# Attention key and value spill regrouped from single heads to head pairs: DRAM layout, on-chip tiles, load ring, and the score and weighing reads

A Trainium2 kernel in raw Bass, reviewed for correctness before it was run.

## The reference

~~~python
import math
import jax, jax.numpy as jnp
from jax import lax
import numpy as np
D_MODEL = 1024
BATCH = 1
SEQ = 1024
DEPTH = 1
MEM_LEN = 256
MLA_HEADS = 8
QK_NOPE_DIM = 64
QK_ROPE_DIM = 32
V_HEAD_DIM = 64
Q_LORA_RANK = 384
KV_LORA_RANK = 256
MLA_OUT = MLA_HEADS * V_HEAD_DIM
CONV_GROUPS = 8
CONV_DIM = 512
CONV_WIDTH = 3
GROUP_DIM = 64
MIX_WIDTH = MLA_OUT + CONV_DIM
IN_PROJ_COLS = Q_LORA_RANK + KV_LORA_RANK + QK_ROPE_DIM + 3 * CONV_DIM
ROPE_THETA = 10000.0
Q_BLOCK = 128
X_HEADS = 4
X_HEAD_DIM = D_MODEL // X_HEADS
PEER_HEADS = 8
PEER_KEYS = 128
PEER_EXPERTS = PEER_KEYS * PEER_KEYS
PEER_QDIM = 128
PEER_TOPK = 16
PEER_BLOCK = 128
EPS = 1e-6
kernel_name = 'hybrid_mla_shortconv_memxattn_peer'
def rmsnorm(t, g):
    tf = t.astype(jnp.float32)
    tf = tf * lax.rsqrt(jnp.mean(tf * tf, axis=-1, keepdims=True) + EPS)
    return (tf * g.astype(jnp.float32)).astype(t.dtype)
def rope_tables(positions, dim, dtype):
    inv = ROPE_THETA ** (-jnp.arange(0, dim, 2, dtype=jnp.float32) / dim)
    ang = positions.astype(jnp.float32)[..., None] * inv
    return jnp.cos(ang).astype(dtype), jnp.sin(ang).astype(dtype)
def apply_rope(t, cos, sin):
    half = t.shape[-1] // 2
    t1, t2 = t[..., :half], t[..., half:]
    return jnp.concatenate([t1 * cos - t2 * sin, t2 * cos + t1 * sin], axis=-1)
def mla_branch(c_q, c_kv, k_rope_raw, cos, sin, g_q, w_uq, g_kv, w_ukv):
    B, S, _ = c_q.shape
    q = (rmsnorm(c_q, g_q) @ w_uq).reshape(B, S, MLA_HEADS, QK_NOPE_DIM + QK_ROPE_DIM)
    q_nope = q[..., :QK_NOPE_DIM]
    q_rope = apply_rope(q[..., QK_NOPE_DIM:], cos[:, :, None, :], sin[:, :, None, :])
    kv = (rmsnorm(c_kv, g_kv) @ w_ukv).reshape(B, S, MLA_HEADS, QK_NOPE_DIM + V_HEAD_DIM)
    k_nope = kv[..., :QK_NOPE_DIM]
    v = kv[..., QK_NOPE_DIM:]
    k_rope = apply_rope(k_rope_raw, cos, sin)
    scale = 1.0 / math.sqrt(QK_NOPE_DIM + QK_ROPE_DIM)
    kpos = jnp.arange(S)
    def block(i):
        start = i * Q_BLOCK
        qn = lax.dynamic_slice_in_dim(q_nope, start, Q_BLOCK, axis=1)
        qr = lax.dynamic_slice_in_dim(q_rope, start, Q_BLOCK, axis=1)
        s = (jnp.einsum('bqhd,bkhd->bhqk', qn, k_nope)
             + jnp.einsum('bqhd,bkd->bhqk', qr, k_rope)).astype(jnp.float32) * scale
        qpos = start + jnp.arange(Q_BLOCK)
        mask = kpos[None, :] <= qpos[:, None]
        s = jnp.where(mask[None, None], s, -jnp.inf)
        p = jax.nn.softmax(s, axis=-1).astype(v.dtype)
        return jnp.einsum('bhqk,bkhd->bqhd', p, v)
    o = lax.map(block, jnp.arange(S // Q_BLOCK))
    return jnp.transpose(o, (1, 0, 2, 3, 4)).reshape(B, S, MLA_OUT)
def short_conv_branch(gate_b, gate_c, hx, conv_w):
    z = gate_c * hx
    zc = lax.conv_general_dilated(
        z, conv_w[:, None, :].astype(z.dtype), window_strides=(1,),
        padding=[(CONV_WIDTH - 1, 0)], dimension_numbers=('NWC', 'WIO', 'NWC'),
        feature_group_count=CONV_DIM)
    return gate_b * zc
def mixer_block(xn, cos, sin, w_in, g_q, w_uq, g_kv, w_ukv, conv_w, g_out, w_o):
    B, S, _ = xn.shape
    proj = xn @ w_in
    o1 = Q_LORA_RANK
    o2 = o1 + KV_LORA_RANK
    o3 = o2 + QK_ROPE_DIM
    o4 = o3 + CONV_DIM
    o5 = o4 + CONV_DIM
    y_mla = mla_branch(proj[..., :o1], proj[..., o1:o2], proj[..., o2:o3],
                       cos, sin, g_q, w_uq, g_kv, w_ukv)
    y_conv = short_conv_branch(proj[..., o3:o4], proj[..., o4:o5], proj[..., o5:], conv_w)
    y = jnp.concatenate([y_mla, y_conv], axis=-1).reshape(B, S, MIX_WIDTH // GROUP_DIM, GROUP_DIM)
    y = rmsnorm(y, g_out.reshape(MIX_WIDTH // GROUP_DIM, GROUP_DIM)).reshape(B, S, MIX_WIDTH)
    return y @ w_o
def memory_xattn(hn, memn, w_xq, w_xkv, w_xo):
    B, S, D = hn.shape
    M = memn.shape[1]
    q = (hn @ w_xq).reshape(B, S, X_HEADS, X_HEAD_DIM)
    kv = (memn @ w_xkv).reshape(B, M, 2, X_HEADS, X_HEAD_DIM)
    k, v = kv[:, :, 0], kv[:, :, 1]
    s = jnp.einsum('bshd,bmhd->bhsm', q, k).astype(jnp.float32) / math.sqrt(X_HEAD_DIM)
    p = jax.nn.softmax(s, axis=-1).astype(v.dtype)
    o = jnp.einsum('bhsm,bmhd->bshd', p, v).reshape(B, S, D)
    return o @ w_xo
def peer_ffn(hn, w_pq, sub_keys, u_experts, v_experts):
    B, S, D = hn.shape
    T = B * S
    xt = hn.reshape(T, D)
    q = (xt @ w_pq).reshape(T, PEER_HEADS, 2, PEER_QDIM // 2)
    s = jnp.einsum('thcd,hcnd->thcn', q, sub_keys).astype(jnp.float32)
    s_top, i_top = lax.top_k(s, PEER_TOPK)
    cand_s = (s_top[:, :, 0, :, None] + s_top[:, :, 1, None, :]).reshape(T, PEER_HEADS, PEER_TOPK * PEER_TOPK)
    cand_i = (i_top[:, :, 0, :, None] * PEER_KEYS + i_top[:, :, 1, None, :]).reshape(T, PEER_HEADS, PEER_TOPK * PEER_TOPK)
    best_s, best_pos = lax.top_k(cand_s, PEER_TOPK)
    experts = jnp.take_along_axis(cand_i, best_pos, axis=-1)
    gates = jax.nn.softmax(best_s, axis=-1).astype(hn.dtype)
    nb = T // PEER_BLOCK
    def block(args):
        xb, eb, gb = args
        u_sel = jnp.take(u_experts, eb, axis=0)
        a = jax.nn.gelu(jnp.einsum('td,thkd->thk', xb, u_sel)) * gb
        v_sel = jnp.take(v_experts, eb, axis=0)
        return jnp.einsum('thk,thkd->td', a, v_sel)
    out = lax.map(block, (xt.reshape(nb, PEER_BLOCK, D),
                          experts.reshape(nb, PEER_BLOCK, PEER_HEADS, PEER_TOPK),
                          gates.reshape(nb, PEER_BLOCK, PEER_HEADS, PEER_TOPK)))
    return out.reshape(B, S, D)
def setup_inputs(seed: int = 0) -> dict:
    key = jax.random.key(seed)
    ks = iter(jax.random.split(key, 32))
    f32 = jnp.float32
    def nrm(shape, scale):
        return jax.random.normal(next(ks), shape, f32) * scale
    def gain(shape):
        return 1.0 + 0.02 * jax.random.normal(next(ks), shape, f32)
    L = DEPTH
    x = jax.random.normal(next(ks), (BATCH, SEQ, D_MODEL), f32)
    mem = jax.random.normal(next(ks), (BATCH, MEM_LEN, D_MODEL), f32)
    offs = jax.random.randint(next(ks), (BATCH, 1), 0, 1024, dtype=jnp.int32)
    positions = offs + jnp.arange(SEQ, dtype=jnp.int32)[None, :]
    return {
        'x': x,
        'mem': mem,
        'positions': positions,
        'g_mix': gain((L, D_MODEL)),
        'w_in': nrm((L, D_MODEL, IN_PROJ_COLS), D_MODEL ** -0.5),
        'g_q': gain((L, Q_LORA_RANK)),
        'w_uq': nrm((L, Q_LORA_RANK, MLA_HEADS * (QK_NOPE_DIM + QK_ROPE_DIM)), Q_LORA_RANK ** -0.5),
        'g_kv': gain((L, KV_LORA_RANK)),
        'w_ukv': nrm((L, KV_LORA_RANK, MLA_HEADS * (QK_NOPE_DIM + V_HEAD_DIM)), KV_LORA_RANK ** -0.5),
        'conv_w': nrm((L, CONV_WIDTH, CONV_DIM), CONV_WIDTH ** -0.5),
        'g_out': gain((L, MIX_WIDTH)),
        'w_o': nrm((L, MIX_WIDTH, D_MODEL), MIX_WIDTH ** -0.5),
        'g_x': gain((L, D_MODEL)),
        'g_mem': gain((L, D_MODEL)),
        'w_xq': nrm((L, D_MODEL, D_MODEL), D_MODEL ** -0.5),
        'w_xkv': nrm((L, D_MODEL, 2 * D_MODEL), D_MODEL ** -0.5),
        'w_xo': nrm((L, D_MODEL, D_MODEL), D_MODEL ** -0.5),
        'g_ffn': gain((L, D_MODEL)),
        'w_pq': nrm((L, D_MODEL, PEER_HEADS * PEER_QDIM), D_MODEL ** -0.5),
        'sub_keys': nrm((L, PEER_HEADS, 2, PEER_KEYS, PEER_QDIM // 2), (PEER_QDIM // 2) ** -0.5),
        'u_experts': nrm((L, PEER_EXPERTS, D_MODEL), D_MODEL ** -0.5),
        'v_experts': nrm((L, PEER_EXPERTS, D_MODEL), PEER_HEADS ** -0.5),
        'g_final': gain((D_MODEL,)),
    }
def reference(x, mem, positions, g_mix, w_in, g_q, w_uq, g_kv, w_ukv, conv_w, g_out, w_o,
              g_x, g_mem, w_xq, w_xkv, w_xo, g_ffn, w_pq, sub_keys, u_experts, v_experts, g_final):
    cos, sin = rope_tables(positions, QK_ROPE_DIM, x.dtype)
    h = x
    for l in range(DEPTH):
        h = h + mixer_block(rmsnorm(h, g_mix[l]), cos, sin, w_in[l], g_q[l], w_uq[l],
                            g_kv[l], w_ukv[l], conv_w[l], g_out[l], w_o[l])
        h = h + memory_xattn(rmsnorm(h, g_x[l]), rmsnorm(mem, g_mem[l]),
                             w_xq[l], w_xkv[l], w_xo[l])
        h = h + peer_ffn(rmsnorm(h, g_ffn[l]), w_pq[l], sub_keys[l], u_experts[l], v_experts[l])
    return rmsnorm(h, g_final)
_drawn_inputs = setup_inputs
def setup_inputs(seed=0):
    import zlib
    import numpy as np
    out = dict(_drawn_inputs(seed))
    spreads = {}
    factors = {'g_q': 3.173, 'g_out': 2.716, 'g_x': 8.0, 'g_mem': 8.0, 'g_ffn': 22.886, 'g_final': 7.96}
    for name, (base, spread) in spreads.items():
        noise = np.random.default_rng([zlib.crc32(name.encode()), seed]).standard_normal(out[name].shape)
        drawn = base * np.exp(spread * noise) if base else spread * noise
        out[name] = __import__('jax').numpy.asarray(drawn.astype(out[name].dtype))
    for name, factor in factors.items():
        out[name] = (out[name] * factor).astype(out[name].dtype)
    return out
~~~

## The kernel before

This version passed the check below.

Parts that the change does not touch are left out, as marked.

~~~python
import math
from contextlib import ExitStack
import concourse.bass as bass
from concourse import mybir
F32 = mybir.dt.float32
BF16 = mybir.dt.bfloat16
U32 = mybir.dt.uint32
I32 = mybir.dt.int32
ALU = mybir.AluOpType
ACT = mybir.ActivationFunctionType
AX_X = mybir.AxisListType.X
P = 128
SEQ = 1024
D = 1024
KT = D // P
BLOCKS = SEQ // P
MEM = 256
HEADS = 8
NOPE, ROPE, VDIM = 64, 32, 64
HALF = ROPE // 2
QK = NOPE + ROPE
QRANK, KVRANK = 384, 256
QT, KVT = QRANK // P, KVRANK // P
LT = QT + KVT
CONV = 512
TAPS = 3
GROUPS, GDIM = 16, 64
XHEADS, XDIM = 4, 256
PHEADS, PKEYS, PDIM = 8, 128, 64
TOPK = 16
EXPERTS = PHEADS * TOPK
EPS = 1e-6
NEG = -1e30
LOWEST = -3e38
ROUNDER = 1.5 * 2 ** 23
TURN_PARTS = (6.28125, 0.0019350051879882812, 2 * math.pi - 6.28125 - 0.0019350051879882812)
PI_BELOW = 3.1415925
HALFC = 512
HB = 2
NG = BLOCKS // HB
GT = HB * P
HH = HB * HEADS
WRING = 4
HSLOTS = 3
WCHUNK = 2048
RING = 6
RECTS = [(0, 1, 16), (1, 1, 8), (2, 2, 5), (4, 4, 3), (8, 8, 1)]
CAND = sum(ni * nj for _, ni, nj in RECTS)
PAIRS = SEQ * TOPK * PHEADS // P // 2
BLOCK_PAIRS = EXPERTS // 2
RR = 8
OWN, ROWS_A_TURN = 3, 4
DIAGS = 4
HHALF = PHEADS // 2
LEAD = 16
PARTS = [(0, 0, 1), (0, 1, 1), (0, 2, 2), (0, 4, 4)] + [(b, hd, HHALF) for b in range(1, BLOCKS) for hd in (0, HHALF)]
PART_AT = {(b * EXPERTS + hd * TOPK) // 2: n for n, (b, hd, _) in enumerate(PARTS)}
PARTS_BEFORE = [sum(first < b for first, *_ in PARTS) for b in range(BLOCKS + 1)]
ROOM = {"x": 3, "xT": 1, "c": 3, "kr": 1, "gc": 3, "hx": 3, "gb": 3, "q": 1, "kv": 1, "qT": 1, "head": 1, "oT": 1,
        "wo": 3, "hT": 2, "ca": 3, "pT": 2, "cb": 3, "nT": 2, "pq": 3, "ps": 1}
FEWER = {"x": 3, "gc": 1, "hx": 1, "gb": 1, "wo": 1, "pT": 1, "nT": 2, "oT": 1, "ps": 1}
FIRST_UNITS = 6
ROOMS = [dict((stage, FIRST_UNITS // 2 if stage == "pq" else 0) for stage in ROOM)] + [dict((stage, n - (FEWER.get(stage, 0) if g == 1 else 0)) for stage, n in ROOM.items()) for g in range(1, NG)]
STAGES = [("x", 1), ("xT", 2 * HB), ("c", 3), ("kr", 1), ("gc", 2), ("hx", 2), ("gb", 2), ("q", 2 * HB), ("kv", 2 * HB),
          ("qT", 2 * HB), ("head", HH + 4), ("oT", HB), ("wo", 2 * HB), ("hT", 1), ("ca", 2 * HB), ("pT", 1), ("cb", 2 * HB),
          ("nT", 1), ("pq", 4), ("ps", 2 * HB)]
HALVED = ("head", "wo", "pT", "cb", "nT", "pq", "ps")
# ... lines 68 to 76 left out
HALVED_PAIRS = halved_pairs()
ROWS = SEQ * EXPERTS // P
OWNED = [n % ROWS_A_TURN < OWN and not (n // 2 in HALVED_PAIRS and n % 2) for n in range(ROWS)]
OWN_BEFORE = [sum(OWNED[:n]) for n in range(ROWS + 1)]
ADDED_BEFORE = [n - OWN_BEFORE[n] for n in range(ROWS + 1)]
POOL_CONSTS = 23
LATENTS = [(0, 2), (2, 1), (3, 2)]
G_MIX, G_Q, G_KV, G_OUT, G_X, G_MEM = 0, KT, KT + QT, KT + QT + KVT, 2 * KT + QT + KVT, 3 * KT + QT + KVT
G_COLS = 4 * KT + QT + KVT
def block_chunks(w):
    return ([(w["w_cq"], c, 4 * QRANK) for c in range(2)]
            + [(w["w_ckvr"], c, 4 * (KVRANK + ROPE)) for c in range(2)]
            + [(w["w_conv"], c, WCHUNK) for c in range(6)]
            + [(w["w_uq"], c, QT * QRANK) for c in range(2)]
            + [(w["w_ukv"], 0, KVT * D)]
            + [("heads", n, 0) for n in range(HSLOTS)]
            + [(w["w_o"], c, WCHUNK) for c in range(4)]
            + [(w["cross_a"], c, WCHUNK) for c in range(4)]
            + [(w["cross_b"], c, WCHUNK) for c in range(4)]
            + [(w["w_pq"], c, WCHUNK) for c in range(2)]
            + [(w["keys"], 0, PHEADS * PKEYS)]
            + [(w["w_pq"], c, WCHUNK) for c in range(2, 4)])
C_CQ, C_CKVR, C_CONV, C_UQ, C_UKV, C_HEAD, C_O, C_A, C_B, C_PQ, C_KEYS = 0, 2, 4, 10, 12, 13, 16, 20, 24, 28, 30
CHUNKS = 33
HRING = 4
FOLDS = [("kv", 0), ("kv", 1), ("a", 0), ("a", 1), ("kv", 2), ("kv", 3), ("b", 0), ("b", 1)]
FOLD_CHUNKS = 2 * len(FOLDS)
FRING = 7
FOLD_RING = sum(n % FRING < WRING for n in range(FOLD_CHUNKS))
def bank_jobs():
    jobs = [("m", "mT", i, "D") for i in range(4)]
    for kind, part in FOLDS:
        jobs += [("m", kind, (2 if kind == "kv" else 8) * part + i, "AD"[i % 2]) for i in range(2 if kind == "kv" else 8)]
        if (kind, part) == FOLDS[0]:
            jobs += [(0, "xT", i, "D") for i in range(2 * HB)]
    for g in range(NG):
# ... lines 113 to 124 left out
        for b in range(HB + 1):
            if b < HB:
                some("q", (2 * b, 2 * b + 1), "A")
                some("kv", (2 * b, 2 * b + 1), "A")
                some("gss", (b,), "A")
            if b:
# ... lines 131 to 150 left out
JOBS = bank_jobs()
JOB = {(part, stage, i): n for n, (part, stage, i, _) in enumerate(JOBS)}
EMPTIER = [who for *_, who in JOBS]
COUNT = [EMPTIER[:n + 1].count(who) for n, who in enumerate(EMPTIER)]
# ... lines 155 to 159 left out
FOLD_LAST = fold_last_jobs()
# ... lines 161 to 175 left out
CHUNK_LAST = chunk_last_jobs()
def early(g, c):
    return g == 0 and C_A <= c < C_PQ
def chunk_arrivals():
    there, counts = [0] * WRING, []
    for no in range(FOLD_RING + NG * CHUNKS):
        g, c = divmod(no - FOLD_RING, CHUNKS)
        there[no % WRING] += 0 if g >= 0 and (C_HEAD <= c < C_O or early(g, c)) else 16
        counts.append(there[no % WRING])
    return counts
CHUNK_IN = chunk_arrivals()
# ... lines 187 to 190 left out
def turn_counts():
    counts = [0]
    for g in range(NG):
        for i in range(HH):
            counts.append(counts[-1] + (2 if key_blocks(g, i) > 4 else 1))
    return counts
TURNS = turn_counts()
KB = 1024
FIRST_BYTE = 16512
LAST_BYTE = 229344
def layer_kernel(nc, w, out):
    ctx = ExitStack()
    with ctx:
        def at(name, kb, shape, dt=F32):
            size = math.prod(shape[1:]) * (2 if dt == BF16 else 4)
            assert FIRST_BYTE + int(kb * KB) + size <= LAST_BYTE, name
            return nc.alloc_sbuf_tensor_at(name, shape, dt, offset=FIRST_BYTE + int(kb * KB))
        def sem(name):
            return ctx.enter_context(nc.semaphore(name))
        def dram(name, shape):
            return nc.dram_tensor(name, shape, F32, kind="Internal").ap()
        keys_d = dram("keys_d", [HEADS, QK, SEQ])
        vals_d = dram("vals_d", [HEADS, P, BLOCKS, VDIM])
        where = [0.0]
        def own(name, shape, dt=F32):
            size = math.prod(shape[1:]) * (2 if dt == BF16 else 4)
            t = at(name, where[0], shape, dt)
            where[0] += (size + 31) // 32 * 32 / KB
            return t
        ident = own("ident", [P, P])
        bones = own("bones", [P, P])
        mask = own("mask", [P, P])
        gcol = own("gcol", [P, G_COLS])
        cos_t = own("cos_t", [P, BLOCKS, HALF])
        sin_t = own("sin_t", [P, BLOCKS, HALF])
        convw = own("convw", [P, TAPS, 4])
        ones = own("ones", [P, 2])
# ... lines 228 to 234 left out
        rinv = own("rinv", [P, 24])
        oss = own("oss", [P, HB, HEADS])
        nmx = own("nmx", [P, 4])
        rsum = own("rsum", [P, HB, HEADS])
        ostd = own("ostd", [P, HB, HEADS])
        orin = own("orin", [P, HB, HEADS])
        xmx = own("xmx", [P, HB, XHEADS])
        xbias = own("xbias", [P, HB, XHEADS])
# ... lines 243 to 272 left out
        top_p = at("top_p", where[0] - 0.5, [P, HHALF, TOPK], U32)
        best_f = own("best_f", [P, PHEADS, TOPK])
        hops = own("hops", [P, PHEADS, TOPK], BF16)
        choice = scores_s[:].rearrange("p b s n -> p b (s n)")
        wbuf = own("wbuf", [P, WRING, WCHUNK])
        h = own("h", [P, HB, D])
        t0 = where[0]
        T = own("T", [P, KT, GT])
        ot = at("ot", t0, [P, HB, HALFC])
        vals_n = at("vals_n", t0 + 4, [P, HEADS, HB, VDIM])
        t0 = where[0]
        T2 = own("T2", [P, KT, GT])
        gcb = at("gcb", t0, [P, 4, GT])
        gsq = at("gsq", t0, [P, 4, GT])
        osq = at("osq", t0, [P, HB, HALFC])
        s0 = where[0]
        qT = at("qT", s0, [QK, HEADS, GT])
        xs = at("xs", s0, [P, HB, D])
        qk0 = at("qk0", s0 + 8, [P, 2 * HEADS, QK])
        qk1 = at("qk1", s0 + 14, [P, 2 * HEADS, QK])
        z = at("z", s0 + 8, [P, 4, GT + 2])
        probs = at("probs", s0 + 8, [P, 3, SEQ])
        xprobs = at("xprobs", s0 + 8, [P, HB, D])
        lat = at("lat", s0 + 20, [P, LT, GT])
        rtmp = at("rtmp", s0 + 25, [P, 2, 2 * HEADS, HALF])
        krs = at("krs", s0 + 27, [P, HB, ROPE])
        probT = at("probT", s0 + 20, [P, 2, SEQ])
        kT_n = at("kT_n", s0 + 28, [QK, HEADS, GT])
        sq = at("sq", s0 + 28, [P, LT, GT])
        g_ffn = at("g_ffn_b", s0 + 20, [P, D])
        junk = at("junk", s0 + 16, [P, D], BF16)
        r0 = s0 + 36
        rows = [at(f"rows{s}", r0 + 8 * s, [P, 2 * D]) for s in range(RR)]
        first_junk = at("first_junk", s0 + 34, [P, D], BF16)
        mems = at("mems", s0, [P, 2, D])
        memx = at("memx", s0 + 8, [P, 2, D])
        memT = at("memT", s0 + 16, [P, KT, MEM])
        fold = [at(f"fold{s}", r0 + 8 * s, [P, 4, HALFC]) for s in range(2)]
        xkT = at("xkT", r0 + 16, [P, KT, MEM])
        xvT = at("xvT", r0 + 24, [P, KT, MEM])
        ang = at("ang", r0 + 32, [P, 4, BLOCKS, HALF])
        fbuf = at("fbuf", r0 + 40, [P, FRING - WRING, WCHUNK])
        folded = at("folded", r0, [P, C_PQ - C_A, WCHUNK])
        posf = at("posf", r0 + 36, [P, BLOCKS])
        invf = at("invf", r0 + 37, [P, HALF])
        posi = at("posi", r0 + 38, [P, BLOCKS], I32)
        ps = ctx.enter_context(nc.psum_tensor("ps", [P, 8, HALFC], F32))
        acc = ps[:, 6:8, :].rearrange("p a c -> p (a c)")
# ... lines 321 to 327 left out
        stream_in = sem("stream_in")
        w_in = [sem(f"w_in{i}") for i in range(WRING)]
        f_in = [sem(f"f_in{i}") for i in range(FRING - WRING)]
        folded_in = [sem(f"folded_in{i}") for i in range(C_PQ - C_A)]
# ... lines 332 to 377 left out
        block = ctx.enter_context(nc.Block())
        def bank(part, stage, i):
            return ps[:, JOB[part, stage, i] % RING, :]
        def filled(eng, part, stage, i):
            eng.wait_ge(bank_set, JOB[part, stage, i] + 1)
        def emptied(eng, part, stage, i):
            n = JOB[part, stage, i]
            eng.wait_ge(act_out if EMPTIER[n] == "A" else dve_out, COUNT[n])
        def chunk_no(g, c):
            return FOLD_RING + g * CHUNKS + c
        def chunk(no):
            return wbuf[:, no % WRING, :]
        def head_keys(g, hd):
            slot = chunk_no(g, C_HEAD + hd % HRING // 2) % WRING
            return wbuf[0:QK, slot, hd % 2 * SEQ:(hd % 2 + 1) * SEQ]
        def head_vals(g, hd):
            return wbuf[:, chunk_no(g, C_HEAD + 2) % WRING, hd % HRING * HALFC:(hd % HRING + 1) * HALFC]
        def fold_chunk(n):
            return wbuf[:, n % FRING, :] if n % FRING < WRING else fbuf[:, n % FRING - WRING, :]
        def fold_in(n):
            return w_in[n % FRING] if n % FRING < WRING else f_in[n % FRING - WRING]
        def chunk_in(eng, no):
            eng.wait_ge(w_in[no % WRING], CHUNK_IN[no])
        def weights(g, c):
            return folded[:, c - C_A, :] if early(g, c) else chunk(chunk_no(g, c))
        def weights_in(eng, g, c):
            if early(g, c):
                eng.wait_ge(folded_in[c - C_A], 16)
            else:
                chunk_in(eng, chunk_no(g, c))
        def tokens(b):
            return slice(b * P, (b + 1) * P)
        def half_cols(half):
            return slice(half * HALFC, (half + 1) * HALFC)
        def head_scores(i, n):
            return ps[:, i % 2 * 2:i % 2 * 2 + 2, :].rearrange("p a c -> p (a c)")[:, 0:n]
# ... lines 414 to 424 left out
        def _(sp):
            def released(no):
                last = CHUNK_LAST[no - WRING]
                if not isinstance(last, tuple):
                    sp.wait_ge(bank_set, last + 1)
                elif last[0] == "score":
                    sp.wait_ge(score_set, last[1] + 1)
                else:
                    sp.wait_ge(weigh_set, last[1] + 1)
            def load_chunk(no, src, cols):
                if no >= WRING:
                    released(no)
                sp.dma_start(wbuf[:, no % WRING, 0:cols], src).then_inc(w_in[no % WRING], 16)
            def load_head(g, hd):
                n = g * HB
                if hd < HRING:
                    released(chunk_no(g, C_HEAD + hd // 2))
                else:
                    sp.wait_ge(score_set, g * HH + HB * (hd - HRING + 1))
                sp.dma_start(head_keys(g, hd)[:, 0:n * P], keys_d[hd, :, 0:n * P]).then_inc(key_in[hd % HRING], 16)
                if hd < HRING:
                    released(chunk_no(g, C_HEAD + 2))
                else:
                    sp.wait_ge(weigh_set, g * HH + HB * (hd - HRING + 1))
                sp.dma_start(head_vals(g, hd)[:, 0:n * VDIM], vals_d[hd, :, 0:n, :].rearrange("p b d -> p (b d)"))\
                    .then_inc(val_in[hd % HRING], 16)
            def loads(g, first, last):
                for c, (src, k, cols) in list(enumerate(block_chunks(w)))[first:last]:
                    if early(g, c):
                        sp.dma_start(folded[:, c - C_A, 0:cols], src[k]).then_inc(folded_in[c - C_A], 16)
                        continue
                    load_chunk(chunk_no(g, c), src[k], cols)
            def load_x(g, dst, there):
                sp.dma_start(dst[:], w["x"][g * GT:(g + 1) * GT, :].rearrange("(b p) d -> p b d", p=P)).then_inc(there, 16)
            def front(g):
                loads(g, 0, C_HEAD)
                if g:
                    sp.wait_ge(h_set, g * HB)
                    load_x(g, h, stream_in)
                    sp.wait_ge(vals_stored, 16 * g)
                    sp.wait_ge(keys_stored, 16 * g)
                    for hd in range(HRING):
                        load_head(g, hd)
                if g + 1 < NG:
                    emptied(sp, g, "kv", 2 * HB - 1)
                    sp.dma_start(vals_d[:, :, g * HB:(g + 1) * HB, :].rearrange("h p b d -> p h b d"), vals_n[:]).then_inc(vals_stored, 16)
                    emptied(sp, g, "kT", 2 * HB - 1)
                    sp.dma_start(keys_d[:, :, g * GT:(g + 1) * GT].rearrange("h k t -> k h t"), kT_n[:]).then_inc(keys_stored, 16)
                if g:
                    for hd in range(HRING, HEADS):
                        load_head(g, hd)
                if g == 0:
                    sp.wait_ge(sincos_set, 1)
                    for s in range(2):
                        sp.wait_ge(fold_stored[s], 16 * 4)
                    loads(g, C_A, C_PQ)
                loads(g, C_O, C_A)
                filled(sp, g, "oT", HB - 1)
                sp.dma_start(g_ffn[:], w["g_ffn"].to_broadcast([P, D])).then_inc(gffn_in, 16)
                if g:
                    loads(g, C_A, C_PQ)
# ... lines 486 to 488 left out
            for name, dst in (("gcol", gcol[:]), ("pos", posi[:])):
                sp.dma_start(dst, w[name]).then_inc(consts_in, 16)
            sp.dma_start(invf[:], w["inv_freq"].to_broadcast([P, HALF])).then_inc(consts_in, 16)
            sp.dma_start(memx[:], w["mem"].rearrange("(m p) d -> p m d", p=P)).then_inc(mem_in, 16)
            load_x(0, h, x_in)
            folds = {"kv": w["w_xkv"], "a": w["w_xqT"], "b": w["w_xo"]}
            for n, (kind, part) in enumerate(FOLDS):
                for q in range(2):
                    no = 2 * n + q
                    if no >= FRING:
                        sp.wait_ge(bank_set, FOLD_LAST[no - FRING] + 1)
                    sp.dma_start(fold_chunk(no), folds[kind][2 * part + q]).then_inc(fold_in(no), 16)
                if n == 1:
                    for k in range(TAPS):
                        sp.dma_start(convw[:, k, :], w["conv_w"][0, k * CONV:(k + 1) * CONV].rearrange("(m p) -> p m", p=P),
                                     allow_slow_non_contiguous=True).then_inc(taps_in, 16)
                    sp.dma_start(g_fin[:], w["g_final"].to_broadcast([P, D])).then_inc(fin_in, 16)
            for g in range(NG):
                front(g)
            for s in range(2):
                sp.wait_ge(out_stored[s], 16 * (BLOCKS // 2))
        @block.gpsimd
        def _(pool):
# ... lines 512 to 550 left out
        def _(act):
            def root(dst, src, width, times=1.0, bias=0):
                return act.activation(dst, src, ACT.Sqrt, bias=eps[:, bias:bias + 1], scale=times / width)
            def keep_h(b):
                act.wait_ge(hn_set, b + 1)
                if b >= 2:
                    act.wait_ge(out_stored[b % 2], 16 * (b // 2))
                act.copy(acc_v[:, b % 2, :], h[:, b % HB, :]).then_inc(h_set, 1)
            def row_work():
                def exp_gates(part):
# ... lines 561 to 597 left out
            def folds():
                for n, (kind, part) in enumerate(FOLDS):
                    if kind == "kv":
# ... lines 601 to 603 left out
                        act.copy(dst[:, k0:k0 + 2, :], bank("m", kind, 2 * part).rearrange("p (k m) -> p k m", k=2))\
                            .then_inc(act_out, 1)
                        continue
                    for q in range(2):
# ... lines 608 to 611 left out
                        for k in (0, 2):
                            i = 8 * part + 4 * q + k
                            filled(act, "m", kind, i)
                            gain = gcol[:, G_X + 4 * q + k:G_X + 4 * q + k + 1] if kind == "a" else 1.0
                            act.activation(fold[q][:, k, :], bank("m", kind, i), ACT.Copy, scale=gain).then_inc(act_out, 1)
                        emptied(act, "m", kind, 8 * part + 4 * q + 2)
                        emptied(act, "m", kind, 8 * part + 4 * q + 3)
# ... lines 619 to 627 left out
            def front(g, work):
# ... lines 629 to 632 left out
                for i, (first, n) in enumerate(LATENTS):
# ... lines 634 to 637 left out
                    for m in range(n):
                        ins = act.activation(lat[:, first + m, :], two[:, m, :], ACT.Copy,
                                             scale=gcol[:, G_Q + first + m:G_Q + first + m + 1])
                    ins.then_inc(act_out, 1)
                take(work, ROOMS[g]["kr"])
                filled(act, g, "kr", 0)
                act.copy(krs[:].rearrange("p b r -> p (b r)"), bank(g, "kr", 0)[:, 0:HB * ROPE]).then_inc(act_out, 1)
                for i in range(2):
                    take(work, ROOMS[g]["gc"])
                    filled(act, g, "gc", i)
                    act.copy(gcb[:, 2 * i:2 * i + 2, :].rearrange("p m t -> p (m t)"), bank(g, "gc", i)).then_inc(act_out, 1)
                filled(act, g, "ss", 0)
                both = bank(g, "ss", 0)
                root(std[:, 4:4 + HB], both[:, 0:HB], QRANK, QK, 1)
                root(std[:, 4 + HB:4 + 2 * HB], both[:, HB:2 * HB], KVRANK).then_inc(act_out, 1)
                take(work, 2 * ROOMS[g]["hx"])
                for i in range(2):
# ... lines 655 to 658 left out
                for b in range(HB + 1):
                    if b < HB:
                        tile = qk[b % 2]
                        for s in range(2):
                            take(work, ROOMS[g]["q"])
                            filled(act, g, "q", 2 * b + s)
                            act.activation(tile[:, 4 * s:4 * s + 4, :],
                                           bank(g, "q", 2 * b + s)[:, 0:QRANK].rearrange("p (h d) -> p h d", h=4),
                                           ACT.Copy, scale=rinv[:, 4 + b:5 + b]).then_inc(act_out, 1)
                        for s in range(2):
                            take(work, ROOMS[g]["kv"])
                            filled(act, g, "kv", 2 * b + s)
                            kv = bank(g, "kv", 2 * b + s).rearrange("p (h d) -> p h d", h=4)
                            act.activation(tile[:, HEADS + 4 * s:HEADS + 4 * s + 4, 0:NOPE], kv[:, :, 0:NOPE], ACT.Copy,
                                           scale=rinv[:, 4 + HB + b:5 + HB + b])
                            act.activation(vals_n[:, 4 * s:4 * s + 4, b, :], kv[:, :, NOPE:], ACT.Copy,
                                           scale=rinv[:, 4 + HB + b:5 + HB + b]).then_inc(act_out, 1)
                        filled(act, g, "gss", b)
                        root(gsq[:, 2 * b:2 * b + 2, :].rearrange("p m t -> p (m t)"), bank(g, "gss", b), GDIM).then_inc(act_out, 1)
                    if b:
                        take(work, ROOMS[g]["qT"])
                        for s in range(2):
                            i = 2 * (b - 1) + s
                            filled(act, g, "qT", i)
                            act.copy(qT[:, 4 * s:4 * s + 4, tokens(b - 1)],
                                     bank(g, "qT", i)[0:QK, :].rearrange("p (h t) -> p h t", h=4)).then_inc(act_out, 1)
                        for s in range(2):
                            i = 2 * (b - 1) + s
                            filled(act, g, "kT", i)
                            act.copy(kT_n[:, 4 * s:4 * s + 4, tokens(b - 1)],
                                     bank(g, "kT", i)[0:QK, :].rearrange("p (h t) -> p h t", h=4)).then_inc(act_out, 1)
                        take(work, ROOMS[g]["qT"])
                def exps(i):
                    n = key_blocks(g, i) * P
                    act.wait_ge(max_set, g * HH + i + 1)
                    act.activation(probs[:, i % 3, 0:n], head_scores(i, n), ACT.Exp, bias=nmx[:, i % 4:i % 4 + 1],
                                   accum_out=rsum[:, i % HB, i // HB:i // HB + 1]).then_inc(prob_set, 1)
                def turned(i, part):
                    n, first = key_blocks(g, i) * P, part * HALFC
                    if first >= n:
                        return
                    j, m = g * HH + i, min(n - first, HALFC)
                    act.wait_ge(turn_set, TURNS[j] + part + 1)
                    if i >= 2 and part == 0:
                        act.wait_ge(weigh_set, j - 1)
                    act.copy(probT[:, i % 2, first:first + m], ps[:, 4, 0:m]).then_inc(pt_set, 1)
                def heads_out(half):
                    act.wait_ge(weigh_set, g * HH + 8 * half + 8)
                    act.wait_ge(yc_set, (g + 1) * 4)
                    src = ps[:, 5, :].rearrange("p (q b d) -> p b q d", q=4, b=HB)
                    cols = slice(4 * VDIM * half, 4 * VDIM * (half + 1))
                    act.copy(ot[:, :, cols].rearrange("p b (q d) -> p b q d", q=4), src)
                    act.activation(osq[:, :, cols].rearrange("p b (q d) -> p b q d", q=4), src, ACT.Square).then_inc(o_out, 1)
                for i in range(HH + 5):
                    if i < HH + 4:
                        take(work, ROOMS[g]["head"])
                    if i >= 12 and (i - 12) % 8 == 0:
                        heads_out((i - 12) // 8)
                    if 3 <= i < HH + 3:
                        turned(i - 3, 0)
                    if 1 <= i < HH + 1:
# ... lines 720 to 722 left out
                act.wait_ge(oss_set, g + 1)
                act.activation(orin[:], ostd[:], ACT.Sqrt, scale=1.0 / VDIM).then_inc(root_set, 1)
                take(work, HB * ROOMS[g]["oT"])
                def squares(stage, b, col):
# ... lines 727 to 729 left out
                def turned_out(stage, i, tile):
                    filled(act, g, stage, i)
                    act.copy(tile[:, 4 * (i % 2):4 * (i % 2) + 4, tokens(i // 2)],
                             bank(g, stage, i).rearrange("p (k t) -> p k t", k=4)).then_inc(act_out, 1)
                def cross_exps(i, before):
                    half, b = i // HB, i % HB
                    act.wait_ge(xmax_set, g * 2 * HB + before + 1)
                    for hh in range(2):
                        hd = 2 * half + hh
                        ins = act.activation(xprobs[:, b, hd * MEM:(hd + 1) * MEM],
                                             bank(g, "ca", i)[:, hh * MEM:(hh + 1) * MEM], ACT.Exp,
                                             bias=xbias[:, b, hd:hd + 1], scale=rinv[:, 12 + b:13 + b],
                                             accum_out=xsum[:, b, hd:hd + 1])
                    ins.then_inc(act_out, 1)
                def queries_out(i):
                    filled(act, g, "pq", i)
                    act.copy(T2[:, 2 * i:2 * i + 2, :].rearrange("p m t -> p (m t)"), bank(g, "pq", i)).then_inc(act_out, 1)
                def scores_out(b, j):
                    for c in range(2):
                        i = 4 * b + 2 * j + c
                        filled(act, g, "ps", i)
                        first = (c * PHEADS + j * 4) * PKEYS
                        act.copy(choice[:, b, first:first + HALFC], bank(g, "ps", i)).then_inc(act_out, 1)
                def block_squares(stage, b, col, dst, times, bias):
                    squares(stage, b, col)
                    act.drain()
                    root(std[:, dst + b:dst + b + 1], ss[:, col + b:col + b + 1], D, times, bias).then_inc(root_set, 1)
                def block_queries_out(b):
                    filled(act, g, "pqb", b)
                    act.copy(T2[:, 0:4, tokens(b)], bank(g, "pqb", b).rearrange("p (m t) -> p m t", m=4)).then_inc(act_out, 1)
                if g == 0:
                    block_squares("wo", 0, 4, 12, XDIM, 2)
# ... lines 762 to 841 left out
        def _(pe):
            def open_bank(part, stage, i):
                n = JOB[part, stage, i]
                if n >= RING:
                    pe.wait_ge(act_out if EMPTIER[n - RING] == "A" else dve_out, COUNT[n - RING])
                return ps[:, n % RING, :]
            def turn(part, stage, i, src, tiles=4, rows=P):
# ... lines 849 to 932 left out
            def front(g, work):
# ... lines 934 to 965 left out
                for b in range(HB + 1):
                    if b < HB:
                        for s in range(2):
# ... lines 969 to 975 left out
                            take(work, ROOMS[g]["q"])
                        chunk_in(pe, chunk_no(g, C_UKV))
                        for s in range(2):
                            dst = open_bank(g, "kv", 2 * b + s)
                            for k in range(KVT):
                                first = k * D + s * HALFC
                                mm = pe.matmul(dst, lat[:, QT + k, tokens(b)],
                                               chunk(chunk_no(g, C_UKV))[:, first:first + HALFC],
                                               start=(k == 0), stop=(k == KVT - 1))
                            mm.then_inc(bank_set, 1)
                            take(work, ROOMS[g]["kv"])
                        dst = open_bank(g, "gss", b)
                        pe.wait_ge(gsq_set, g * 2 + b + 1)
                        pe.matmul(dst, bones[:], gsq[:, 2 * b:2 * b + 2, :].rearrange("p m t -> p (m t)"), start=True, stop=True)\
                            .then_inc(bank_set, 1)
                    if b:
                        pe.wait_ge(qk_set, g * HB + b)
                        tile = qk[(b - 1) % 2]
                        for s in range(2):
                            turn(g, "qT", 2 * (b - 1) + s, lambda k: tile[:, 4 * s + k, :], rows=QK)
                        take(work, ROOMS[g]["qT"])
                        for s in range(2):
                            turn(g, "kT", 2 * (b - 1) + s, lambda k: tile[:, HEADS + 4 * s + k, :], rows=QK)
                        take(work, ROOMS[g]["qT"])
                emptied(pe, g, "kT", 2 * HB - 1)
                def score(i):
                    b, hd = i % HB, i // HB
                    n = key_blocks(g, i) * P
                    dst = head_scores(i, n)
                    if b == 0 and g:
                        pe.wait_ge(key_in[hd % HRING], 32 * (g - 1) + 16 * (hd // HRING + 1))
                    if i >= 2:
                        pe.wait_ge(prob_set, g * HH + i - 1)
                    old = g * GT
                    for c in range(0, old, HALFC):
                        m = min(HALFC, old - c)
                        pe.matmul(dst[:, c:c + m], qT[:, hd, tokens(b)], head_keys(g, hd)[:, c:c + m], start=True, stop=True,
                                  skip_group_check=True)
                    pe.matmul(dst[:, old:n], qT[:, hd, tokens(b)], kT_n[:, hd, 0:n - old], start=True, stop=False,
                              skip_group_check=True)
                    pe.matmul(dst[:, n - P:n], ident[:], mask[:], start=False, stop=True, skip_group_check=True)\
                        .then_inc(score_set, 1)
                def turn_probs(i, part):
                    j = g * HH + i
                    blocks = range(4 * part, min(4 * part + 4, key_blocks(g, i)))
                    if not blocks:
                        return
                    pe.wait_ge(prob_set, j + 1)
                    if TURNS[j] + part:
                        pe.wait_ge(pt_set, TURNS[j] + part)
                    for k in blocks:
                        tr = pe.transpose(ps[:, 4, k % 4 * P:(k % 4 + 1) * P], probs[:, i % 3, k * P:(k + 1) * P], ident[:])
                    tr.then_inc(turn_set, 1)
                def weigh(i):
                    b, hd = i % HB, i // HB
                    blocks = key_blocks(g, i)
                    if b == 0 and g:
                        pe.wait_ge(val_in[hd % HRING], 32 * (g - 1) + 16 * (hd // HRING + 1))
                    pe.wait_ge(pt_set, TURNS[g * HH + i + 1])
                    if i % 8 == 0 and g + i:
                        pe.wait_ge(o_out, 2 * g + i // 8)
                    for k in range(blocks):
                        v = head_vals(g, hd)[:, k * VDIM:(k + 1) * VDIM] if k < g * HB else vals_n[:, hd, k - g * HB, :]
                        mm = pe.matmul(ps[:, 5, i % 8 * VDIM:(i % 8 + 1) * VDIM], probT[:, i % 2, k * P:(k + 1) * P], v,
                                       start=(k == 0), stop=(k == blocks - 1))
                    mm.then_inc(weigh_set, 1)
                for i in range(HH + 4):
                    if i < HH:
                        score(i)
                    if 3 <= i < HH + 3:
                        turn_probs(i - 3, 0)
                    take(work, ROOMS[g]["head"])
                    if i >= 4:
                        weigh(i - 4)
                    if 3 <= i < HH + 3:
                        turn_probs(i - 3, 1)
                take(work, HB * ROOMS[g]["oT"])
# ... lines 1053 to 1167 left out
        def _(dve):
# ... lines 1169 to 1342 left out
            def folds():
                for n, (kind, part) in enumerate(FOLDS):
# ... lines 1345 to 1354 left out
                    for q in range(2):
# ... lines 1356 to 1358 left out
                        for k in (1, 3):
# ... lines 1360 to 1364 left out
                            else:
                                dve.tensor_copy(fold[q][:, k, :], bank("m", kind, i)).then_inc(dve_out, 1)
            def add_to_h(g, stage, i):
                half, b = i // HB, i % HB
# ... lines 1369 to 1373 left out
            def front(g, work):
# ... lines 1375 to 1388 left out
                for i in range(2):
# ... lines 1390 to 1392 left out
                    dve.tensor_tensor(z[:, 2 * i:2 * i + 2, 2:], gcb[:, 2 * i:2 * i + 2, :],
                                      bank(g, "hx", i).rearrange("p (m t) -> p m t", m=2), ALU.mult).then_inc(dve_out, 1)
                dve.drain()
                if g == 0:
# ... lines 1397 to 1407 left out
                for i in range(2):
                    take(work, ROOMS[g]["gb"])
                    filled(dve, g, "gb", i)
                    dve.tensor_tensor(T2[:, 4 + 2 * i:6 + 2 * i, :], T2[:, 4 + 2 * i:6 + 2 * i, :],
                                      bank(g, "gb", i).rearrange("p (m t) -> p m t", m=2), ALU.mult).then_inc(dve_out, 1)
                def turned_pairs(b):
                    tile = qk[b % 2]
# ... lines 1415 to 1447 left out
                def biggest(i):
                    n = key_blocks(g, i) * P
                    dve.wait_ge(score_set, g * HH + i + 1)
                    dve.tensor_reduce(nmx[:, i % 4:i % 4 + 1], head_scores(i, n), AX_X, ALU.max, negate=True).then_inc(max_set, 1)
                for i in range(HH + 4):
                    take(work, ROOMS[g]["head"])
# ... lines 1454 to 1592 left out
def kernel(**inputs):
# ... lines 1594 to 1623 left out
    w = {k: nc.dram_tensor("in_" + k, a.shape, mybir.dt.from_np(a.dtype), kind="ExternalInput").ap() for k, a in arrays.items()}
    for name in ("cross_a", "cross_b"):
        w[name] = nc.dram_tensor(name, [4, P, WCHUNK], F32, kind="Internal").ap()
    out = nc.dram_tensor("out", [1, SEQ, D], F32, kind="ExternalOutput").ap()
# ... lines 1628 to 1630 left out
~~~

## The change

The keys and values of earlier token groups are kept in DRAM and reloaded for each later group. This version stores them by pairs of heads, with the two heads' blocks side by side, so each load or store moves longer contiguous runs and half as many load DMAs are issued. The ring becomes two pair slots for keys and two for values in the same `wbuf` chunks. The score matmuls pick one head out of the pair through a strided block view.

~~~diff
--- before.py
+++ after.py
@@ -97,9 +97,10 @@
             + [(w["keys"], 0, PHEADS * PKEYS)]
             + [(w["w_pq"], c, WCHUNK) for c in range(2, 4)])
 C_CQ, C_CKVR, C_CONV, C_UQ, C_UKV, C_HEAD, C_O, C_A, C_B, C_PQ, C_KEYS = 0, 2, 4, 10, 12, 13, 16, 20, 24, 28, 30
 CHUNKS = 33
-HRING = 4
+HPAIRS = HEADS // 2
+HRING = 2
 FOLDS = [("kv", 0), ("kv", 1), ("a", 0), ("a", 1), ("kv", 2), ("kv", 3), ("b", 0), ("b", 1)]
 FOLD_CHUNKS = 2 * len(FOLDS)
 FRING = 7
 FOLD_RING = sum(n % FRING < WRING for n in range(FOLD_CHUNKS))
@@ -208,10 +209,10 @@
         def sem(name):
             return ctx.enter_context(nc.semaphore(name))
         def dram(name, shape):
             return nc.dram_tensor(name, shape, F32, kind="Internal").ap()
-        keys_d = dram("keys_d", [HEADS, QK, SEQ])
-        vals_d = dram("vals_d", [HEADS, P, BLOCKS, VDIM])
+        keys_d = dram("keys_d", [HPAIRS, QK, BLOCKS, 2, P])
+        vals_d = dram("vals_d", [HPAIRS, P, BLOCKS, 2, VDIM])
         where = [0.0]
         def own(name, shape, dt=F32):
             size = math.prod(shape[1:]) * (2 if dt == BF16 else 4)
             t = at(name, where[0], shape, dt)
@@ -278,9 +279,9 @@
         h = own("h", [P, HB, D])
         t0 = where[0]
         T = own("T", [P, KT, GT])
         ot = at("ot", t0, [P, HB, HALFC])
-        vals_n = at("vals_n", t0 + 4, [P, HEADS, HB, VDIM])
+        vals_n = at("vals_n", t0 + 4, [P, HPAIRS, HB, 2, VDIM])
         t0 = where[0]
         T2 = own("T2", [P, KT, GT])
         gcb = at("gcb", t0, [P, 4, GT])
         gsq = at("gsq", t0, [P, 4, GT])
@@ -296,9 +297,9 @@
         lat = at("lat", s0 + 20, [P, LT, GT])
         rtmp = at("rtmp", s0 + 25, [P, 2, 2 * HEADS, HALF])
         krs = at("krs", s0 + 27, [P, HB, ROPE])
         probT = at("probT", s0 + 20, [P, 2, SEQ])
-        kT_n = at("kT_n", s0 + 28, [QK, HEADS, GT])
+        kT_n = at("kT_n", s0 + 28, [QK, HPAIRS, HB, 2, P])
         sq = at("sq", s0 + 28, [P, LT, GT])
         g_ffn = at("g_ffn_b", s0 + 20, [P, D])
         junk = at("junk", s0 + 16, [P, D], BF16)
         r0 = s0 + 36
@@ -386,13 +387,13 @@
         def chunk_no(g, c):
             return FOLD_RING + g * CHUNKS + c
         def chunk(no):
             return wbuf[:, no % WRING, :]
-        def head_keys(g, hd):
-            slot = chunk_no(g, C_HEAD + hd % HRING // 2) % WRING
-            return wbuf[0:QK, slot, hd % 2 * SEQ:(hd % 2 + 1) * SEQ]
-        def head_vals(g, hd):
-            return wbuf[:, chunk_no(g, C_HEAD + 2) % WRING, hd % HRING * HALFC:(hd % HRING + 1) * HALFC]
+        def pair_keys(g, pair):
+            return wbuf[0:QK, chunk_no(g, C_HEAD + pair % HRING) % WRING, 0:2 * g * GT]
+        def pair_vals(g, pair):
+            first = pair % HRING * (WCHUNK // HRING)
+            return wbuf[:, chunk_no(g, C_HEAD + 2) % WRING, first:first + 2 * g * HB * VDIM]
         def fold_chunk(n):
             return wbuf[:, n % FRING, :] if n % FRING < WRING else fbuf[:, n % FRING - WRING, :]
         def fold_in(n):
             return w_in[n % FRING] if n % FRING < WRING else f_in[n % FRING - WRING]
@@ -434,21 +435,21 @@
             def load_chunk(no, src, cols):
                 if no >= WRING:
                     released(no)
                 sp.dma_start(wbuf[:, no % WRING, 0:cols], src).then_inc(w_in[no % WRING], 16)
-            def load_head(g, hd):
+            def load_pair(g, pair):
                 n = g * HB
-                if hd < HRING:
-                    released(chunk_no(g, C_HEAD + hd // 2))
+                if pair < HRING:
+                    released(chunk_no(g, C_HEAD + pair))
                 else:
-                    sp.wait_ge(score_set, g * HH + HB * (hd - HRING + 1))
-                sp.dma_start(head_keys(g, hd)[:, 0:n * P], keys_d[hd, :, 0:n * P]).then_inc(key_in[hd % HRING], 16)
-                if hd < HRING:
+                    sp.wait_ge(score_set, g * HH + 2 * HB * (pair - HRING + 1))
+                sp.dma_start(pair_keys(g, pair), keys_d[pair, :, 0:n].rearrange("k b e t -> k (b e t)")).then_inc(key_in[pair % HRING], 16)
+                if pair < HRING:
                     released(chunk_no(g, C_HEAD + 2))
                 else:
-                    sp.wait_ge(weigh_set, g * HH + HB * (hd - HRING + 1))
-                sp.dma_start(head_vals(g, hd)[:, 0:n * VDIM], vals_d[hd, :, 0:n, :].rearrange("p b d -> p (b d)"))\
-                    .then_inc(val_in[hd % HRING], 16)
+                    sp.wait_ge(weigh_set, g * HH + 2 * HB * (pair - HRING + 1))
+                sp.dma_start(pair_vals(g, pair), vals_d[pair, :, 0:n].rearrange("p b e d -> p (b e d)"))\
+                    .then_inc(val_in[pair % HRING], 16)
             def loads(g, first, last):
                 for c, (src, k, cols) in list(enumerate(block_chunks(w)))[first:last]:
                     if early(g, c):
                         sp.dma_start(folded[:, c - C_A, 0:cols], src[k]).then_inc(folded_in[c - C_A], 16)
@@ -462,18 +463,20 @@
                     sp.wait_ge(h_set, g * HB)
                     load_x(g, h, stream_in)
                     sp.wait_ge(vals_stored, 16 * g)
                     sp.wait_ge(keys_stored, 16 * g)
-                    for hd in range(HRING):
-                        load_head(g, hd)
+                    for pair in range(HRING):
+                        load_pair(g, pair)
                 if g + 1 < NG:
                     emptied(sp, g, "kv", 2 * HB - 1)
-                    sp.dma_start(vals_d[:, :, g * HB:(g + 1) * HB, :].rearrange("h p b d -> p h b d"), vals_n[:]).then_inc(vals_stored, 16)
+                    sp.dma_start(vals_d[:, :, g * HB:(g + 1) * HB].rearrange("r p b e d -> p r (b e d)"),
+                                 vals_n[:].rearrange("p r b e d -> p r (b e d)")).then_inc(vals_stored, 16)
                     emptied(sp, g, "kT", 2 * HB - 1)
-                    sp.dma_start(keys_d[:, :, g * GT:(g + 1) * GT].rearrange("h k t -> k h t"), kT_n[:]).then_inc(keys_stored, 16)
+                    sp.dma_start(keys_d[:, :, g * HB:(g + 1) * HB].rearrange("r k b e t -> k r (b e t)"),
+                                 kT_n[:].rearrange("k r b e t -> k r (b e t)")).then_inc(keys_stored, 16)
                 if g:
-                    for hd in range(HRING, HEADS):
-                        load_head(g, hd)
+                    for pair in range(HRING, HPAIRS):
+                        load_pair(g, pair)
                 if g == 0:
                     sp.wait_ge(sincos_set, 1)
                     for s in range(2):
                         sp.wait_ge(fold_stored[s], 16 * 4)
@@ -670,9 +673,9 @@
                             filled(act, g, "kv", 2 * b + s)
                             kv = bank(g, "kv", 2 * b + s).rearrange("p (h d) -> p h d", h=4)
                             act.activation(tile[:, HEADS + 4 * s:HEADS + 4 * s + 4, 0:NOPE], kv[:, :, 0:NOPE], ACT.Copy,
                                            scale=rinv[:, 4 + HB + b:5 + HB + b])
-                            act.activation(vals_n[:, 4 * s:4 * s + 4, b, :], kv[:, :, NOPE:], ACT.Copy,
+                            act.activation(vals_n[:, 2 * s:2 * s + 2, b], kv[:, :, NOPE:].rearrange("p (r e) d -> p r e d", e=2), ACT.Copy,
                                            scale=rinv[:, 4 + HB + b:5 + HB + b]).then_inc(act_out, 1)
                         filled(act, g, "gss", b)
                         root(gsq[:, 2 * b:2 * b + 2, :].rearrange("p m t -> p (m t)"), bank(g, "gss", b), GDIM).then_inc(act_out, 1)
                     if b:
@@ -684,10 +687,10 @@
                                      bank(g, "qT", i)[0:QK, :].rearrange("p (h t) -> p h t", h=4)).then_inc(act_out, 1)
                         for s in range(2):
                             i = 2 * (b - 1) + s
                             filled(act, g, "kT", i)
-                            act.copy(kT_n[:, 4 * s:4 * s + 4, tokens(b - 1)],
-                                     bank(g, "kT", i)[0:QK, :].rearrange("p (h t) -> p h t", h=4)).then_inc(act_out, 1)
+                            act.copy(kT_n[:, 2 * s:2 * s + 2, b - 1],
+                                     bank(g, "kT", i)[0:QK, :].rearrange("p (r e t) -> p r e t", r=2, e=2)).then_inc(act_out, 1)
                         take(work, ROOMS[g]["qT"])
                 def exps(i):
                     n = key_blocks(g, i) * P
                     act.wait_ge(max_set, g * HH + i + 1)
@@ -1001,19 +1004,21 @@
                 def score(i):
                     b, hd = i % HB, i // HB
                     n = key_blocks(g, i) * P
                     dst = head_scores(i, n)
-                    if b == 0 and g:
-                        pe.wait_ge(key_in[hd % HRING], 32 * (g - 1) + 16 * (hd // HRING + 1))
+                    pair, e = hd // 2, hd % 2
+                    if b == 0 and e == 0 and g:
+                        pe.wait_ge(key_in[pair % HRING], 32 * (g - 1) + 16 * (pair // HRING + 1))
                     if i >= 2:
                         pe.wait_ge(prob_set, g * HH + i - 1)
                     old = g * GT
                     for c in range(0, old, HALFC):
                         m = min(HALFC, old - c)
-                        pe.matmul(dst[:, c:c + m], qT[:, hd, tokens(b)], head_keys(g, hd)[:, c:c + m], start=True, stop=True,
-                                  skip_group_check=True)
-                    pe.matmul(dst[:, old:n], qT[:, hd, tokens(b)], kT_n[:, hd, 0:n - old], start=True, stop=False,
-                              skip_group_check=True)
+                        older = pair_keys(g, pair).rearrange("k (b e t) -> k b e t", e=2, t=P)
+                        pe.matmul(dst[:, c:c + m].rearrange("p (b t) -> p b t", t=P), qT[:, hd, tokens(b)],
+                                  older[:, c // P:(c + m) // P, e], start=True, stop=True, skip_group_check=True)
+                    pe.matmul(dst[:, old:n].rearrange("p (b t) -> p b t", t=P), qT[:, hd, tokens(b)],
+                              kT_n[:, pair, 0:(n - old) // P, e], start=True, stop=False, skip_group_check=True)
                     pe.matmul(dst[:, n - P:n], ident[:], mask[:], start=False, stop=True, skip_group_check=True)\
                         .then_inc(score_set, 1)
                 def turn_probs(i, part):
                     j = g * HH + i
@@ -1028,15 +1033,17 @@
                     tr.then_inc(turn_set, 1)
                 def weigh(i):
                     b, hd = i % HB, i // HB
                     blocks = key_blocks(g, i)
-                    if b == 0 and g:
-                        pe.wait_ge(val_in[hd % HRING], 32 * (g - 1) + 16 * (hd // HRING + 1))
+                    pair, e = hd // 2, hd % 2
+                    if b == 0 and e == 0 and g:
+                        pe.wait_ge(val_in[pair % HRING], 32 * (g - 1) + 16 * (pair // HRING + 1))
                     pe.wait_ge(pt_set, TURNS[g * HH + i + 1])
                     if i % 8 == 0 and g + i:
                         pe.wait_ge(o_out, 2 * g + i // 8)
                     for k in range(blocks):
-                        v = head_vals(g, hd)[:, k * VDIM:(k + 1) * VDIM] if k < g * HB else vals_n[:, hd, k - g * HB, :]
+                        v = (pair_vals(g, pair)[:, (2 * k + e) * VDIM:(2 * k + e + 1) * VDIM] if k < g * HB
+                             else vals_n[:, pair, k - g * HB, e])
                         mm = pe.matmul(ps[:, 5, i % 8 * VDIM:(i % 8 + 1) * VDIM], probT[:, i % 2, k * P:(k + 1) * P], v,
                                        start=(k == 0), stop=(k == blocks - 1))
                     mm.then_inc(weigh_set, 1)
                 for i in range(HH + 4):
~~~

## The check

The check is the build for the chip, then a run in the instruction-level simulator with its race detector on. The run must end, and the outputs must be finite and agree with the reference within bounds. The ways it can end:

A. it passes
B. a data race: two accesses to the same memory (SBUF, PSUM or DRAM) that nothing orders, a PSUM bank conflict among them
C. a semaphore race: a wait that different increments can meet, or an increment or clear that is not ordered with a wait and can change what the wait sees
D. deadlock or hang: instructions wait on each other for ever, whether the build finds the cycle, the simulator stops, or the run times out
E. NaN or inf turns up in an output or on the way
F. wrong values: finite, but they differ from the reference by more than the check allows
G. a read of memory that was never written or still holds another tile's data, or an access out of bounds
H. the build refuses the kernel: no space, an operand or instruction that the hardware rules do not allow, or a check of the builder such as low-precision accumulation
I. the chip stops the program with an error

## The review, before the run

**Ring slots and capacity.** Pair keys fill `0:2 * g * GT` of one slot, at most 2·3·256 = 1536 of 2048 columns. Pair values start at 0 or 1024 and need at most 2·3·2·64 = 768 columns. At g = 0 neither view is used: the older-key loop is empty and `k < g * HB` is false.

The chunk at `C_HEAD` still holds heads 0, 1, 4, 5, and the next one heads 2, 3, 6, 7. The last readers per slot are therefore those of the old ring, and an unchanged `CHUNK_LAST` table remains right.

**Overwriting a ring slot.** Pair 2 replaces pair 0 after `score_set >= g*HH + 2*HB*(pair - HRING + 1)`, which is 16g + 4. Scores run i = 2·hd + b, so pair 0 is i = 0..3 and the count is exact. Pair 3 waits for 16g + 8, covering i = 4..7. Values use the same numbers on `weigh_set`, and `weigh` reads them in the same order.

**Load semaphores.** Each `key_in` and `val_in` entry receives two loads per group, 32 in all. The waits are 32(g−1) + 16 and 32(g−1) + 32, so 16/32, 48/64 and 80/96 for g = 1, 2, 3. Waiting only at `b == 0 and e == 0` suffices because TensorE takes the pair's four steps afterwards in order. A slot's second load is issued only after scores (or weighings) that followed the first wait, so two loads never fill one threshold together.

**Progress.** SP issues pair 2 keys after score 3, pair 2 values after weigh 3 (loop trip 7), pair 3 keys after score 7, and pair 3 values after weigh 7 (trip 11). TensorE needs them at trips 8, 12, 12 and 16. No cycle. SP's final wait here is still 16g + 8 on `weigh_set`, as with head 7 before.

**On-chip layouts.** `vals_n` and `kT_n` keep 4 KiB and 8 KiB, so the overlays do not move. The value copy sends heads 4s..4s+3 to pairs 2s, 2s+1; source and destination are both [128, 2, 2, 64]. The key copy splits the bank as `(r e t)`, matching the four 128-column transposes. ScalarE already handles three free dimensions in `heads_out`.

**DRAM layout.** Stores write blocks g·HB to (g+1)·HB; loads read blocks 0 to g·HB. The block ranges are disjoint, so pair 2 and 3 loads may overlap the current store. Earlier stores are covered by `vals_stored` and `keys_stored` at 16g. Each `(b e t)` and `(b e d)` merge is contiguous.

**Score matmuls.** `older[:, c // P:(c + m) // P, e]` is [96, m/128, 128], matching the reshaped destination. Widths are 256, 512, and 512 + 256 for g = 1, 2, 3. The current-group part starts at 0, 256, 512 or 768 and is at most 256 wide, so no matmul crosses a bank or exceeds 512 columns.

At g = 1 and 3 its `start=True` clears bits over older columns in the same bank. The Trainium skill's PSUM page says this clears only status bits, not data. Those columns take no further add, and the mask lands on columns just written, as before.

**Value reads.** `(2 * k + e) * VDIM` agrees with the `b e d` order, and `vals_n[:, pair, k - g * HB, e]` is [128, 64]. fp32 throughout; the summation order over keys and dimensions is unchanged.

**Least trust.** Two places. The matmuls now take a moving operand with two free dimensions and a block step of 256; the shapes match and a strided moving operand is legal, but the builder must accept it. `HRING` also changes meaning from heads to pairs, so any omitted expression with it, above all in `chunk_last_jobs`, would shift. The needed release points stay the same, and fewer ring semaphores would be harmless.

Chances: A 0.86, B 0.02, C 0.01, D 0.03, E 0.01, F 0.02, G 0.01, H 0.03, I 0.01.

Forecast: A

## The result

The version passed the check. It also gave the right result on a Trainium2 chip.

## Why

The change keeps the geometry of the old ring and doubles the unit, so each old ordering has a counterpart per pair.

**Ring slots.** Old heads 0, 1, 4, 5 shared the chunk at `C_HEAD` through `hd % HRING // 2`, and heads 2, 3, 6, 7 the next one. With `HRING = 2`, `C_HEAD + pair % HRING` puts pairs 0 and 2, the same heads 0, 1, 4, 5, in that same chunk. `released(chunk_no(g, C_HEAD + pair))` asks for the same two chunk numbers as before. Had `HRING` stayed 4, pair 2 would have addressed the value chunk and pair 3 the chunk after it.

**Overwriting a slot in flight.** Pair 0 is read by scores i = 0 to 3. The load of pair 2 waits on `score_set` for `g * HH + 2 * HB * (pair - HRING + 1)`, which is 16g + 4, and pair 3 waits for 16g + 8. The value loads wait for the same numbers on `weigh_set`. Without the factor 2 the wait would be 16g + 2, and the DMA could overwrite head 1's keys before scores 2 and 3 had read them (not run).

**Arrival counts.** Each entry of `key_in` and `val_in` gains 32 per group. The waits `32 * (g - 1) + 16 * (pair // HRING + 1)` are 16 and 32, then 48 and 64, then 80 and 96 for g = 1, 2, 3. Waiting only at `e == 0` is enough because TensorE issues the pair's four steps after that wait. The second load into a slot cannot be in flight with the first, because it waits for reads that themselves waited for the first.

**Progress.** SP issues, in code order, pair 2 keys, pair 2 values, pair 3 keys and pair 3 values. They become free after TensorE trips 3, 7, 7 and 11 of the loop over `HH + 4`. They are needed at trips 8, 12, 12 and 16. Every release comes before its need, even with SP strictly in order.

**Layout.** Writers and readers agree on block, then head in pair, then element. ScalarE writes `kT_n[:, 2 * s:2 * s + 2, b - 1]` and `vals_n[:, 2 * s:2 * s + 2, b]`. The stores merge `(b e t)` and `(b e d)`, and the readers use `older[:, c // P:(c + m) // P, e]` and `(2 * k + e) * VDIM`. A value offset in the order head, then block would have taken values of the wrong head or the wrong block and given finite wrong output (not run).

**Strided operand.** `kT_n[:, pair, 0:(n - old) // P, e]` steps 256 elements between blocks and stays inside one partition's row of 2048. The Trainium skill's "SBUF — State Buffer" requires exactly that: partitions come from dimension 0 alone, and later steps run along the partition. The build, the simulator and the chip all took this operand.

**DRAM.** Group g stores blocks from g·HB on and loads only blocks below g·HB. The late loads of pairs 2 and 3 therefore touch no block that the group's own store writes. Earlier stores are covered by `vals_stored` and `keys_stored` at 16g.

**Not settled.** The body of `chunk_last_jobs` and the declarations of `key_in` and `val_in` are not printed. The pass shows only that they fit the new ring. No timing is shown, so whether longer runs and fewer loads gained anything is open.

## On a chip

The point to weigh on silicon is whether a semaphore threshold can be reached by mixed partial increments of two DMAs in flight, a hazard that the Trainium skill's "DMA: Bandwidth & Descriptors" describes. Outcome C of the check covers waits that different increments can meet, and it did not occur. The slot-reuse waits in `load_pair` keep at most one load in flight per `key_in` or `val_in` entry, which rests on the code. The version also gave the right result on a Trainium2 chip, though no run isolates this point.

## The review in hindsight

The review forecast A and was right. The deciding step was "Pair 2 replaces pair 0 after `score_set >= g*HH + 2*HB*(pair - HRING + 1)`, which is 16g + 4", because a ring whose unit doubles is most exposed at its reuse wait. The trip table under "Progress" closed the deadlock suspicion with numbers, and the arrival counts closed early passing.

It named two places of least trust: the moving operand with two free dimensions, and the changed meaning of `HRING`. The first was closed by the build and both runs. The second rested on lines that are not printed. The review argued that the needed release points stay the same because the same heads share the same chunks, and the pass is consistent with that.

## What to carry to other kernels

When a ring changes its unit, recompute four things with numbers: the slot map, the reuse wait, the arrival threshold and the last reader of each slot. Recount each reuse wait from the steps that now read one slot, and check that a slot's second load cannot be in flight with its first on the same semaphore. When a layout gains a dimension, follow one index from the writer through store and load to the reader, and confirm that later strides stay inside one partition's row.
